# A change to a kernel

A Trainium2 kernel in raw Bass. Each change is traced through the code before it is run; then its result is given, and at the end why.

## The inputs

From the reference program:

~~~python
D_MODEL = 1024
BATCH = 1
SEQ = 256
DEPTH = 1
D_CONV = D_MODEL // 2
D_POOL = D_MODEL // 2
D_SC = D_MODEL // 2
CONV_A_K = 31
SC_K = 3
POOL_WINDOWS = (2, 4, 8, 16)
N_POOL_GROUPS = len(POOL_WINDOWS)
POOL_GROUP_DIM = D_POOL // N_POOL_GROUPS
POOL_OUT_DIM = D_MODEL // N_POOL_GROUPS
MAX_WINDOW = max(POOL_WINDOWS)
N_BRANCH = 3
PROJ_SPLITS = (D_CONV, 2 * D_CONV, 2 * D_CONV + D_POOL, 2 * D_CONV + D_POOL + D_SC,
               2 * D_CONV + D_POOL + 2 * D_SC, 2 * D_CONV + D_POOL + 3 * D_SC)
D_IN_PROJ = 2 * D_CONV + D_POOL + 3 * D_SC + N_BRANCH * D_MODEL
N_MEM = 256
XATTN_HEADS = 4
XATTN_HEAD_DIM = D_MODEL // XATTN_HEADS
MOE_GROUPS = 4
EXPERTS_PER_GROUP = 4
N_EXPERTS = MOE_GROUPS * EXPERTS_PER_GROUP
EXPERT_TOP_K = 2
D_EXPERT = D_MODEL // 4
EPS = 1e-6
GRID_W = 64
ATT_HEADS = 8
ATT_KV_HEADS = 2
ATT_HEAD_DIM = 64
ATT_Q_DIM = ATT_HEADS * ATT_HEAD_DIM
ATT_KV_DIM = ATT_KV_HEADS * ATT_HEAD_DIM
ATT_BLOCK = 128
ROPE_THETA = 10000.0
X_HEADS = 4
def setup_inputs(seed=0):
    out = dict(first_inputs(seed))
    for name, value in second_inputs(seed + 1).items():
        if name != "x":
            out[name + "_2"] = value
    return out
def setup_inputs(seed=0):
    import zlib
    import numpy as np
    out = dict(_drawn_inputs(seed))
    spreads = {}
    factors = {'pool_scale': 3.448,
     'norm_x_g': 8.0,
     'norm_mem_g': 3.503,
     'b_rg': 28.109,
     'b_re': 22.265,
     'q_norm_g_2': 8.0,
     'k_norm_g_2': 6.54,
     'conv_b_2': 3.912,
     'hg_lb_2': 2.778,
     'hg_out_norm_g_2': 3.006}
    for name, (base, spread) in spreads.items():
        noise = np.random.default_rng([zlib.crc32(name.encode()), seed]).standard_normal(out[name].shape)
        drawn = base * np.exp(spread * noise) if base else spread * noise
        out[name] = jnp.asarray(drawn.astype(out[name].dtype))
    for name, factor in factors.items():
        out[name] = (out[name] * factor).astype(out[name].dtype)
    return out
~~~

## The kernel

This version passes the check below. Parts that the changes do not touch are left out, as marked.

~~~python
from contextlib import ExitStack
import numpy as np
import concourse.bass as bass
from concourse import mybir
ALU = mybir.AluOpType
ACT = mybir.ActivationFunctionType
F32 = mybir.dt.float32
F32R = mybir.dt.float32r
BF16 = mybir.dt.bfloat16
I32 = mybir.dt.int32
AX_X = mybir.AxisListType.X
P = 128
T = 256
# ... lines 14 to 20 left out
UNITS = 4
EARLY = 2
SB = 3
STAT = 7
ACC = 4
# ... lines 26 to 29 left out
EXPERTS = 16
# ... lines 31 to 33 left out
QH = 8
# ... lines 35 to 46 left out
C_V2 = C_MOE + 3 * EXPERTS
# ... lines 48 to 79 left out
U_XO2 = U_ATT2 + 8
U_FFN = U_XO2 + 4
BY_COLUMNS = (7, 9)
# ... lines 83 to 92 stand in the diff
def slot_gate(p, i):
    return (0, 4, 1, 2 + i)[p]
def banks(p, i):
    return (4, 2, 4, 2 * i)[p]
FIRST_PASS = [sum(len(windows(p)) for p, _ in EXPERT_ORDER[:n]) for n in range(EXPERTS + 1)]
def gate_half(n):
# ... lines 99 to 110 stand in the diff
SUM_TILES = {0: (0, 2, 4, 6), 4: (0, 6), 5: (0, 2, 4, 6)}
def sum_tiles(k):
    return SUM_TILES.get(k, (0,))
# ... lines 114 to 121 left out
for _name, _n in (("mix_g", 8), ("pool_s", 8), ("x_g", 8), ("mem_g", 8), ("ffn_g", 8), ("f_g", 8),
# ... lines 123 to 127 left out
    _at += _n
# ... lines 129 to 131 left out
for _name, _n in (("ident", 128), ("rcnt", 4 * PADW), ("cos", T), ("sin", T), ("rot", 128),
# ... lines 133 to 135 left out
    _at += _n
# ... lines 137 to 139 left out
for _name, _n in (("slot", SLOTS), ("earlier", P), ("bias", 20), ("group", 4), ("tie", 4), ("row", 4)):
    MOE[_name] = _at
    _at += _n
NMOE = _at
def build(nc, stream, xt_in, memt_in, mem2t_in, small_in, const_in, mask_in, router_in, moe_in, gain_in, out_rows):
    ctx = ExitStack()
    with ctx:
        def sb(name, shape, dt=F32):
            return ctx.enter_context(nc.sbuf_tensor(name, shape, dt))
        def sem(name):
            return ctx.enter_context(nc.semaphore(name))
        psum = ctx.enter_context(nc.psum_tensor("psum", [P, 8, 512], F32))
# ... lines 152 to 180 left out
        WORK = 12800
        ACT_AT = 8192
        PAIR = DK * T
        LINE = 512
        X_AT = WORK + 8
        HID_AT = WORK + LINE // 4 + 5 * T
        Y_AT = X_AT + 2 * PAIR
# ... lines 188 to 192 left out
        def at(name, start, shape, dt):
            return nc.alloc_sbuf_tensor_at(name, shape, dt, offset=area_at + 4 * start)
        work = at("work", 0, [P, WORK], F32)
        xh, xl = (at(n, X_AT + i * PAIR, [P, DK, T], F32R) for i, n in enumerate(("xh", "xl")))
        yh, yl = (at(n, Y_AT + i * PAIR, [P, DK, T], F32R) for i, n in enumerate(("yh", "yl")))
        ypair = at("ypair", Y_AT, [P, 2 * PAIR], F32)
        slots = at("slots", 0, [P, 2, DK, SLOTS], F32R)
# ... lines 200 to 205 stand in the diff
        def f32(ap):
            return ap.bitcast(F32)
        def mc(name, n, i=0):
            return moe_const[:, MOE[name] + i:MOE[name] + i + n]
# ... lines 210 to 215 left out
        class Region:
            def __init__(self, start=0):
                self.at = start
            def __call__(self, *dims):
# ... lines 220 to 225 left out
                elif len(dims) == 3:
# ... lines 227 to 266 left out
        both = r(2, 2 * T)
# ... lines 268 to 353 left out
        half_done = sem("half_done")
# ... lines 355 to 366 left out
        x_new = sem("x_new")
# ... lines 368 to 431 left out
        gathered = sem("gathered")
        gather_act = sem("gather_act")
        gate_step = sem("gate_step")
# ... lines 435 to 440 stand in the diff
        low_copied = sem("low_rows_copied")
        both_added = sem("both_rows_added")
        hid_made = sem("hid_made")
# ... lines 444 to 446 left out
        y_hi = sem("y_hi")
        y_split = sem("y_split")
# ... lines 449 to 495 left out
            def upto(self, c):
                while self.next <= min(c, HALVES - 1):
                    self.issue(self.next, 0)
                    self.skip_to(self.next + 1)
# ... lines 500 to 518 left out
        def others_gathered(j):
            return 4 + OTHER_ORDER.index(j) + 1
        def other_by_act(j):
            return j < 8 or j % 2 == 0
        def other_taken(j):
            mine = [x for x in OTHER_ORDER if other_by_act(x) == other_by_act(j)]
            return 2 + mine.index(j) + 1
        def in_attention_order(heads, group, turn, out):
            for h in range(group):
                turn(h)
            for g in range(0, heads, group):
                if g + group < heads:
                    turn(g + group)
                out(g)
                for h in range(g + group + 1, min(g + 2 * group, heads)):
                    turn(h)
        def turn_units(u, heads, group, between=None):
            seq = []
            in_attention_order(heads, group, lambda h: seq.extend(["turn"] + ["between"] * (between[h] if between else 0)),
# ... lines 538 to 546 left out
        def _(sp):
            group_at = {}
            def load(c):
                if c in MOE_HALVES:
                    p, h = MOE_HALVES[c]
# ... lines 552 to 566 left out
            for c in range(RAW, HALVES):
                b = c - RAW
                if b in NATIVE:
                    sp.wait_ge(half_done, b + 1)
# ... lines 571 to 580 left out
        def _(pe):
# ... lines 582 to 601 left out
            def project(n, x):
                u = units.take()
                free_bank(u)
                for j in range(2):
                    c = 2 * n + j
                    wait_split(c)
                    columns(psum[:, u % UNITS, j * T:(j + 1) * T], SLOT[c], x).then_inc(half_done, 1)
            def project_rows(n, x):
                u = units.take()
                free_bank(u)
                for j in range(2):
                    c = 2 * n + j
                    wait_split(c)
                    for t in range(TT):
                        q = slice(t * P, (t + 1) * P)
                        for kk in range(DK // 2):
                            k = j * DK // 2 + kk
                            w = slice(kk * 256, (kk + 1) * 256)
                            last = three(psum[:, u % UNITS, t * 256:(t + 1) * 256], x[0][:, k, q], x[1][:, k, q],
                                         wh[:, SLOT[c], w], wl[:, SLOT[c], w], k == 0 and t == 0, k == DK - 1,
                                         skip_group_check=True)
                    last.then_inc(half_done, 1)
            def project_two(n, x, ready):
                u0 = units.take(2)
                free_bank(u0 + 1)
                for i, m, end in ((0, 0, 1), (1, 0, 1), (2, 0, 1), (0, 1, 2), (1, 1, 2), (2, 1, 2), (3, 0, 2),
# ... lines 628 to 638 left out
                    if m == 3:
                        last.then_inc(half_done, 1)
# ... lines 641 to 650 left out
            def native_two(n, u0):
# ... lines 652 to 668 left out
                for i in range(4):
                    if i == 1:
                        pe.wait_ge(x_new, 4 * 6)
# ... lines 672 to 676 left out
                    last.then_inc(half_done, 1)
            def project_mix_two(n):
# ... lines 679 to 695 left out
                for i in range(4):
# ... lines 697 to 701 left out
                    product(i, (2, 3), stop=True).then_inc(half_done, 1)
            def two_units(n, x, u0, wait_tile=None):
                def part(m, end=None):
# ... lines 705 to 707 left out
                    for i in range(4):
# ... lines 709 to 718 left out
                        if end == 4:
                            last.then_inc(half_done, 1)
# ... lines 721 to 763 left out
            def attention(base, heads, group, scores, values, between=None):
# ... lines 765 to 789 left out
                def out(g):
                    u = units.take()
                    free_bank(u)
                    pe.wait_ge(copied, base + g + group)
# ... lines 794 to 801 left out
                def rest():
# ... lines 803 to 823 left out
            def project_native(n, x, tile_ready=None, between=None):
                u = units.take()
                free_bank(u)
                for j in range(2):
# ... lines 828 to 839 left out
                    last.then_inc(half_done, 1)
                    if between and j == 0:
                        between()
            def native_rows(n, x, u):
                products = [(j, t, kk) for j in range(2) for t in range(TT) for kk in range(DK // 2)]
                def part(start, stop):
                    if start == 0:
                        free_bank(u)
                    for j, t, kk in products[start:stop]:
# ... lines 849 to 851 left out
                        last = matmul(psum[:, u % UNITS, t * 256:(t + 1) * 256], x[:, k, t * P:(t + 1) * P],
                                      raw[:, c % RAW, kk * 256:(kk + 1) * 256], k == 0 and t == 0, k == DK - 1,
                                      skip_group_check=True)
                        if t == TT - 1 and kk == DK // 2 - 1:
                            last.then_inc(half_done, 1)
# ... lines 857 to 890 left out
            for m in range(4):
                u = units.take()
                free_bank(u)
                for j in range(2):
                    last = matmul(psum[:, u % UNITS, j * T:(j + 1) * T],
                                  raw[:, (2 * C_POOL + 1) % RAW, m * 256 + j * P:m * 256 + (j + 1) * P], pT[:, m, :], True, True)
                    if m == 3:
                        last.then_inc(half_done, 1)
                if m < 3:
                    last.then_inc(pool_full, 1)
            for m in range(4):
                for i, (high, low, ready) in enumerate(((cy_h, cy_l, c_split), (ay_h, ay_l, a_split))):
# ... lines 903 to 907 left out
                    for j in range(2):
                        for k in range(4):
                            w = slice(k * 256 + j * P, k * 256 + (j + 1) * P)
                            last = three(psum[:, u % UNITS, j * T:(j + 1) * T], wh[:, SLOT[c], w], wl[:, SLOT[c], w],
                                         high[:, k, :], low[:, k, :], k == 0, k == 3)
                    last.then_inc(half_done, 1)
# ... lines 914 to 921 left out
            early, rest = attention(0, 4, 1, cross_scores, cross_values)
# ... lines 923 to 925 left out
            rest()
# ... lines 927 to 929 left out
            def key(start, stop):
                for i in range(start, stop):
# ... lines 932 to 937 left out
                    if k == DK - 1:
                        last.then_inc(half_done, 1)
# ... lines 940 to 962 left out
            def turn_x(t):
                q = slice(t * P, (t + 1) * P)
                for k in range(DK):
                    out = psum[:, turn_bank(t) + k // 4, (k % 4) * P:(k % 4 + 1) * P]
                    matmul(out, xh[:, k, q], ident_r[:], k % 4 == 0, False, skip_group_check=True)
                    last = matmul(out, xl[:, k, q], ident_r[:], False, True, skip_group_check=True)
# ... lines 969 to 975 left out
            matmul(psum[:, STAT, 0:4], mc("earlier", P), ohg[:, 0, :], True, True)
            matmul(psum[:, STAT, 4:8], ones, ohg[:, 0, :], True, False)
            matmul(psum[:, STAT, 4:8], mc("earlier", P), ohg[:, 1, :], False, True)
# ... lines 979 to 996 left out
            def gather_other(j):
                if j >= 4:
                    pe.wait_ge(gather_act if other_by_act(j - 4) else gather_dve, other_taken(j - 4))
                elif j == 3:
                    pe.wait_ge(gather_dve, 2)
                elif j == 0:
                    pe.wait_ge(act_free, act_count(U_K2))
                k = j // 2
                x = (turn_h, turn_l)[j % 2]
                for t in range(TT):
                    last = matmul(psum[:, j % 4, 0:SLOTS - P], x[:, t, k * P:(k + 1) * P], slot_of[:, t, P:SLOTS],
                                  t == 0, t == TT - 1)
                last.then_inc(gathered, 1)
            def gates_and_others():
                gather_other(3)
                for t in range(TT):
                    matmul(psum[:, 4, t * P:(t + 1) * P], dest[:, t:t + 1].to_broadcast([P, P]), ident, True, True)
                gather_other(0)
                pe.wait_ge(gates_ready, 1)
                for w in range(4):
# ... lines 1017 to 1021 left out
                    if w:
                        gather_other(w + 3)
                gather_other(7)
            pe.wait_ge(slot_rest, TT)
            gather_other(1)
            gather_other(2)
# ... lines 1028 to 1040 stand in the diff
                        if h == 3 and p == 3 and w == 3:
                            last.then_inc(first_done, 1)
                        for kk in range(2):
                            k = 2 * h + kk
                            col = slice(kk * 512, (kk + 1) * 512)
                            if p == 0:
                                last = two_products(psum[:, 6 + q % 2, :], slots[:, 0, k, 0:P],
                                                    wh[:, SLOT[c], col], wl[:, SLOT[c], col], k == 0, k == DK - 1)
                            else:
                                last = three(psum[:, 6 + q % 2, :], slots[:, 0, k, w * P:(w + 1) * P],
                                             slots[:, 1, k, w * P:(w + 1) * P], wh[:, SLOT[c], col], wl[:, SLOT[c], col],
                                             k == 0, k == DK - 1)
                    last.then_inc(half_done, 1)
            def turn_hidden(n, i=0):
                q = FIRST_PASS[n] + i
                rows = FEW if EXPERT_ORDER[n][0] == 0 else P
                pe.wait_ge(hid_made, q + 1)
                for f in range(2):
                    last = nc.tensor.transpose(psum[:, 6 + q % 2, f * P:f * P + rows],
                                               hid[0:rows, q % 2, f * P:(f + 1) * P], ident[0:rows, 0:rows])
                last.then_inc(hid_turned, 1)
            def expert_down(n, fs):
                p, j = EXPERT_ORDER[n]
                if n == 0:
                    pe.wait_ge(gates_taken, 1)
# ... lines 1066 to 1072 stand in the diff
                        for h in range(2):
                            col = slice(h * 512, (h + 1) * 512)
                            start, stop = j == 0 and f == 0 and p != 1, j == 3 and f == 1 and p != 1
                            if p == 0:
                                last = two_products(psum[:, banks(p, i) + h, :], hid_h[:, q % 4, f, :],
                                                    wh[:, SLOT[c], col], wl[:, SLOT[c], col], start, stop)
                            else:
                                last = three(psum[:, banks(p, i) + h, :], hid_h[:, q % 4, f, :], hid_l[:, q % 4, f, :],
# ... lines 1081 to 1120 stand in the diff
                def product(a, t, k, tok, w, c, half):
                    return matmul(psum[:, ACC + 2 * tok + half, :], a[:, t % 2, k, tok * P:(tok + 1) * P],
                                  w[:, SLOT[c], half * 512:(half + 1) * 512], False, False, skip_group_check=True)
                def down(c0, t, i):
# ... lines 1125 to 1135 left out
                    for k in range(2):
# ... lines 1137 to 1140 left out
                        last.then_inc(half_done, 1)
# ... lines 1142 to 1158 left out
                def turn_residual():
                    pe.wait_ge(x_new, 4 * 6)
# ... lines 1161 to 1166 left out
                def step(t, i):
                    c0 = 2 * (first_chunk + 2 + 3 * t)
                    for q in range(2):
                        u = u0 + 2 * t + q
                        pe.wait_ge(unit_free, i * UNITS + freed(U_FFN) + u - UNITS + 1 - U_FFN + q)
                        for j in range(2):
                            c = c0 + 2 * q + j
                            pe.wait_ge(low_ready, i * per_pass + split_count(c))
                            columns(psum[:, u % UNITS, j * T:(j + 1) * T], SLOT[c], xg).then_inc(half_done, 1)
# ... lines 1176 to 1187 left out
            pe.wait_ge(x_new, 12)
# ... lines 1189 to 1192 left out
            def level(i):
                h = 2 ** (i - 1) if i else 0
                for hp in range(2):
# ... lines 1196 to 1200 left out
                    for hd in (2 * hp, 2 * hp + 1):
                        for c in range(2):
# ... lines 1203 to 1205 left out
                            elif i < 8:
# ... lines 1207 to 1265 left out
            def fill(i, tokens=(0, 1)):
# ... lines 1267 to 1271 left out
                elif j == 0:
# ... lines 1273 to 1278 left out
                else:
                    for t in tokens:
                        for kk in range(DK // 2):
                            k = j * DK // 2 + kk
                            last = matmul(psum[:, STAT, t * 256:(t + 1) * 256], x[:, k, t * P:(t + 1) * P],
                                          raw[:, c % RAW, kk * 256:(kk + 1) * 256], k == 0 and t == 0, k == DK - 1,
                                          skip_group_check=True)
                if tokens[-1] == TT - 1:
                    last.then_inc(half_done, 1)
# ... lines 1288 to 1325 left out
            early, rest = attention(4, QH, 2, gqa_scores, gqa_values, beside_attention)
# ... lines 1327 to 1351 left out
            early, rest = attention(12, 4, 1, cross_scores, cross_values)
# ... lines 1353 to 1364 left out
        def _(act):
# ... lines 1366 to 1399 left out
            def out_units(k, chunk, unit, gain_name, beyond):
                for m in range(4):
                    high.upto(min(2 * (chunk + m) + 5, 2 * chunk + 7) if m < 3 else beyond)
                    act.wait_ge(half_done, 2 * (chunk + m) + 2)
# ... lines 1404 to 1406 left out
            def next_input(n, k, name, base):
                for m in range(4):
                    q = slice(2 * m, 2 * m + 2)
                    act.wait_ge(x_new, base + m + 1)
# ... lines 1411 to 1416 left out
            def round_high(c, i):
                act.wait_ge(landed[c % RAW], i * PASS_LANDED + 16 * (c // RAW + 1))
                if SLOT_BEFORE[c] is not None:
                    act.wait_ge(half_done, i * PASS + (SLOT_BEFORE[c] + 1))
                nc.scalar.copy(wh[:, SLOT[c], :], raw[:, c % RAW, :]).then_inc(hi_ready, 1)
            high = Splitter(round_high)
            def after(n):
                high.upto(2 * n + 1 + SPLIT)
# ... lines 1425 to 1430 left out
            high.upto(4)
# ... lines 1432 to 1434 left out
            high.upto(5)
# ... lines 1436 to 1442 left out
            def from_unit(n, u, out, f=ACT.Copy):
                after(n)
                act.wait_ge(half_done, 2 * n + 2)
# ... lines 1446 to 1464 left out
            def split_memory(i, pair, parts=range(4)):
                act.wait_ge(memn_ready, i + 1)
                for m in parts:
                    q = slice(2 * m, 2 * m + 2)
                    nc.scalar.copy(pair[:, q, :], memn[:, i, q, :]).then_inc(mem_hi, 1)
            act.wait_ge(half_done, 2 * C_K1)
            split_memory(0, xh)
# ... lines 1472 to 1485 left out
            high.upto(2 * C_MERGE + 1)
# ... lines 1487 to 1544 left out
            high.upto(2 * (C_MERGE + 3) + 1)
            from_unit(C_V1B, 43, vm[:, :, 768:1024])
            for n in range(C_WO, C_Q1):
                after(n)
                square_part(3, n - C_WO, xT, x_new, 0)
# ... lines 1550 to 1560 left out
            for n in range(C_XO1, C_K2):
                high.upto(min(2 * n + 5, 2 * C_K2 - 1))
                square_part(4, n - C_XO1, xT, x_new, 4)
# ... lines 1564 to 1577 left out
            def hidden_high(n, i=0):
                q = FIRST_PASS[n] + i
                rows = FEW if EXPERT_ORDER[n][0] == 0 else P
                act.wait_ge(hid_turned, q + 1)
                nc.scalar.copy(hid_h[:, q % 4, :, 0:rows],
# ... lines 1583 to 1589 stand in the diff
                                       psum[:, banks(p, i) + h, :].rearrange("p (o s) -> p o s", o=4)
                                       ).then_inc(y_hi, 1)
            def take_key(m):
                act.wait_ge(half_done, 2 * (C_K2 + m) + 2)
                nc.scalar.copy(kT[:, 2 * m:2 * m + 2, :], unit_view(U_K2 + m)).then_inc(act_free, 1)
            def take_first(i):
                act.wait_ge(gathered, i + 1)
                out, got = first_view(i)
                nc.scalar.copy(out, got).then_inc(gather_act, 1)
            def take_other(j):
                act.wait_ge(gathered, others_gathered(j))
                out, got = other_view(j)
                nc.scalar.copy(out, got).then_inc(gather_act, 1)
# ... lines 1603 to 1608 left out
            high.upto(2 * C_MOE)
# ... lines 1610 to 1612 left out
            high.upto(2 * C_MOE + 2)
            take_first(2)
            high.upto(2 * C_MOE + 3)
            take_key(0)
            take_other(1)
            take_other(2)
# ... lines 1619 to 1634 stand in the diff
                    expert_silu(FIRST_PASS[n + 1] - 1)
                high.upto(gate_half(n) + 7)
                if p == 0:
                    few_silu(q, j)
                if n == 0:
                    for i in range(4, 8):
                        take_other(i)
# ... lines 1642 to 1660 stand in the diff
                last = 2 * (first_chunk + 2 + 3 * (count - 1)) + 3
                assert high.next == 2 * (first_chunk + 2) + 4, (high.next, first_chunk)
                whole = passes if last < HALVES else passes - 1
# ... lines 1664 to 1666 left out
                high.skip_to(2 * (first_chunk + 2) + 4 + PASS * whole)
                for t in range(2 * whole, count - 1):
                    step(t, 0)
                high.skip_to(2 * (first_chunk + 2 + 3 * (count - 1)) + 4)
            squares(5, xT, x_new, 8)
# ... lines 1672 to 1676 left out
            for m in range(4):
                square_part(6, m, xT, x_new, 12)
# ... lines 1679 to 1707 left out
            def take_fill(n):
                act.wait_ge(half_done, 2 * (C_FILL + n) + 2)
# ... lines 1710 to 1722 left out
            def beside_attention(h):
# ... lines 1724 to 1727 left out
                elif h == 4:
                    high.upto(2 * C_WO2 + 1)
                elif h == 6:
# ... lines 1731 to 1733 left out
                    high.upto(2 * C_WO2 + 3)
# ... lines 1735 to 1751 left out
            high.upto(2 * C_Q2 + 3)
            next_input(0, 8, "pre_x_g", 16)
            act.wait_ge(half_done, 2 * C_V2B + 2)
# ... lines 1755 to 1765 left out
            high.upto(2 * C_FFN + 6)
# ... lines 1767 to 1789 left out
            high.upto(2 * C_FFN + 7)
# ... lines 1791 to 1797 left out
            for t in range(TT):
                for h in range(2):
                    m = 2 * t + h
                    act.wait_ge(sum_done, 4 + m + 1)
                    fn(sq_flat[:, 512 * m:512 * (m + 1)], psum[:, ACC + m, :], ACT.Square,
# ... lines 1803 to 1851 left out
        def _(dve):
# ... lines 1853 to 1860 left out
            def tt(out, a, b, op):
                return v.tensor_tensor(out, a, b, op)
# ... lines 1863 to 1865 left out
            rest = Splitter(subtract)
            def full(n):
                rest.upto(2 * n + 3)
                dve.wait_ge(half_done, 2 * n + 2)
# ... lines 1870 to 1895 left out
            def residual(chunk, name):
                for m in range(4):
# ... lines 1898 to 1905 left out
                    tt(q, unit_view(u), q, ALU.add).then_inc(x_new, 1)
# ... lines 1907 to 1910 left out
                    dve.wait_ge(x_new, upd[0])
# ... lines 1912 to 2026 left out
            def split_memory(i, h, l, parts=range(4)):
                for m in parts:
                    q = slice(2 * m, 2 * m + 2)
                    dve.wait_ge(mem_hi, 4 * i + m + 1)
                    last = tt(l[:, q, :], memn[:, i, q, :], f32(h[:, q, :]), ALU.subtract)
                    if m == 3:
                        last.then_inc(mem_split, 1)
# ... lines 2034 to 2073 left out
            for m in range(4):
# ... lines 2075 to 2083 left out
                tt(yl[:, q, :], merged[:, q, :], f32(yh[:, q, :]), ALU.subtract).then_inc(merged_ready, 1)
# ... lines 2085 to 2099 left out
            def attention(base, heads, group, scale, take_out, between=None, ahead=None):
# ... lines 2101 to 2127 left out
                def out(g):
                    dve.wait_ge(o_done, base + g + group)
# ... lines 2130 to 2136 left out
                def rest():
# ... lines 2138 to 2142 left out
                    in_attention_order(heads, group, turn, out)
                return (early, rest, invert) if between else (early, rest)
            def cross_out(h, u):
                q = slice(2 * h, 2 * h + 2)
                link(v.tensor_copy(yh[:, q, :], unit_view(u)))
                return tt(yl[:, q, :], unit_view(u), f32(yh[:, q, :]), ALU.subtract)
# ... lines 2149 to 2152 left out
            early, later = attention(0, 4, 1, 1.0 / 16, cross_out, ahead=lambda i: rest.upto(2 * C_XO1 + 2 + i))
# ... lines 2154 to 2177 left out
            for t in range(TT):
                last = v.scalar_tensor_tensor(lt[:, t, :], psum[:, 6, 20 * t:20 * (t + 1)], cols[:, 1, t:t + 1],
                                              mc("bias", 20), ALU.mult, ALU.add)
# ... lines 2181 to 2184 left out
            link(tt(eqp[:], lt[:, :, 0:4], b4(gmx[:]), ALU.is_equal))
            link(tt(eqp[:], eqp[:], prio, ALU.mult))
            link(v.tensor_reduce(eqm[:], eqp[:], AX_X, ALU.max))
            tt(ohg[:], eqp[:], b4(eqm[:]), ALU.is_equal).then_inc(groups_ready, 1)
# ... lines 2189 to 2197 left out
            link(v.scalar_tensor_tensor(size, count, 4.0, mc("tie", 4), ALU.mult, ALU.add))
# ... lines 2199 to 2201 left out
            link(tt(larger[:], mc("group", 4).unsqueeze(2).to_broadcast([P, 4, 4]),
                    rank.unsqueeze(1).to_broadcast([P, 4, 4]), ALU.is_equal))
            link(tt(larger[:], larger[:], mc("group", 4).unsqueeze(1).to_broadcast([P, 4, 4]), ALU.mult))
# ... lines 2205 to 2209 left out
            link(v.tensor_scalar(second, rank, 1.0, over, ALU.is_equal, ALU.mult))
            v.tensor_scalar(shared[:, 0:1], mc("row", 1, 3), over, None, ALU.is_lt)
            v.tensor_scalar(shared[:, 1:2], mc("row", 1, 3), over, None, ALU.is_ge)
# ... lines 2213 to 2217 left out
            for t in range(TT):
                v.tensor_scalar(slot_of[:, t, 0:P], mc("slot", P), dest[:, t:t + 1], None,
                                ALU.is_equal).then_inc(slot_ready, 1)
# ... lines 2221 to 2223 left out
            for t in range(TT):
                v.tensor_scalar(slot_of[:, t, P:SLOTS], mc("slot", SLOTS - P, P), dest[:, t:t + 1], None,
                                ALU.is_equal).then_inc(slot_rest, 1)
            def take_first(i):
                dve.wait_ge(gathered, i + 1)
                out, got = first_view(i)
                v.tensor_copy(out, got).then_inc(gather_dve, 1)
            def take_other(j):
                dve.wait_ge(gathered, others_gathered(j))
                out, got = other_view(j)
                v.tensor_copy(out, got).then_inc(gather_dve, 1)
            def best(values, top, chosen):
                link(v.tensor_reduce(top[:], values[:], AX_X, ALU.max))
                link(tt(eqp[:], values[:], b4(top[:]), ALU.is_equal))
                link(tt(eqp[:], eqp[:], prio, ALU.mult))
                link(v.tensor_reduce(eqm[:], eqp[:], AX_X, ALU.max))
                link(tt(chosen[:], eqp[:], b4(eqm[:]), ALU.is_equal))
# ... lines 2241 to 2245 left out
            rest.upto(2 * C_MOE)
            take_first(1)
            rest.upto(2 * C_MOE + 2)
            take_first(3)
            rest.upto(2 * C_MOE + 3)
# ... lines 2251 to 2276 left out
            def hidden_low(n, i=0):
                q = FIRST_PASS[n] + i
                few = EXPERT_ORDER[n][0] == 0
                turned = psum[:, 6 + q % 2, 0:T].rearrange("p (f s) -> p f s", f=2)
                dve.wait_ge(hid_hi, q + 1)
                if few:
                    low = tt(hid_h[:, q % 4, :, FEW:P], turned[:, :, 0:FEW], f32(hid_h[:, q % 4, :, 0:FEW]), ALU.subtract)
                else:
                    low = tt(hid_l[:, q % 4], turned, f32(hid_h[:, q % 4]), ALU.subtract)
                low.then_inc(hid_split, 1)
# ... lines 2287 to 2309 stand in the diff
                    dve.wait_ge(silu_done, q + 1)
                    if p == 0:
                        made = v.scalar_tensor_tensor(hid[0:FEW, q % 2, :], both[0:FEW, q % 2, T:2 * T],
                                                      gslot[0:FEW, g, j:j + 1], sg[0:FEW, q % 2, :], ALU.mult, ALU.mult)
                    else:
                        made = v.scalar_tensor_tensor(hid[:, q % 2, :], psum[:, 6 + q % 2, T:2 * T],
# ... lines 2316 to 2339 stand in the diff
                passes = (count - 1) // 2
                assert rest.next == 2 * (first_chunk + 2) + ahead, (rest.next, first_chunk)
                last = 2 * (first_chunk + 2 + 3 * (count - 1)) + 3
# ... lines 2343 to 2348 left out
                in_loop[0], in_loop[1] = before + 2 * whole, 0
                rest.skip_to(2 * (first_chunk + 2) + ahead + PASS * whole)
                return whole
            for m in range(4):
                dve.wait_ge(sum_done, m + 1)
                q = xT[:, 2 * m:2 * m + 2, :]
                tt(q, psum[:, ACC + m, :].rearrange("p (j t) -> p j t", j=2), q, ALU.add).then_inc(x_new, 1)
            upd[0] += 4
            rest.upto(2 * C_WIN2)
            copy_unit(C_V2, v_dst(0))
            recip(5)
            dve.wait_ge(rstd_ready, 6)
            for m in range(4):
# ... lines 2362 to 2364 left out
                last.then_inc(x_new, 1)
                upd[0] += 1
                dve.wait_ge(x_new, upd[0])
                gain("pre_mix_g", m)
                if m < 2:
                    rest.upto(2 * C_WIN2 + 2 + m)
# ... lines 2371 to 2411 left out
            for n, j0 in enumerate((4, 0, 2)):
# ... lines 2413 to 2415 left out
                row = psum[:, u % UNITS, 0:w * T].rearrange("p (a t) -> p a t", a=w)
                v.scalar_tensor_tensor(aqn[:, j0:j0 + w, :], row, sm("q_g" if j0 < 4 else "k_g"), aqk[:, j0:j0 + w, :],
# ... lines 2418 to 2420 left out
            for n, j0 in enumerate((4, 0, 2)):
# ... lines 2422 to 2425 left out
                row = psum[:, u % UNITS, 0:w * T].rearrange("p (a t) -> p a t", a=w)
                if n:
                    dve.wait_ge(roped, n)
                if j0 < 4:
                    tt(rtmp[:, 0:w, :], row, sin, ALU.mult).then_inc(unit_free, 1)
                    link(tt(aqk[:, j0:j0 + w, :], aqn[:, j0:j0 + w, :], cos, ALU.mult))
                    dve.wait_ge(unit_free, freed(u + 1))
                else:
                    tt(rtmp[:, 0:w, :], row, sin, ALU.mult)
# ... lines 2435 to 2475 left out
            def collect(i):
                if i:
                    dve.wait_ge(unit_free, freed(collected[0]))
                for hp in range(2):
# ... lines 2480 to 2489 left out
                    elif i < 8:
# ... lines 2491 to 2495 left out
            def split_mix(m):
                q = slice(2 * m, 2 * m + 2)
                dve.wait_ge(unit_free, freed(units.n))
                link(v.tensor_copy(yh[:, q, :], mix2[:, q, :]))
                tt(yl[:, q, :], mix2[:, q, :], f32(yh[:, q, :]), ALU.subtract).then_inc(mix_split, 1)
            def beside_attention(h):
# ... lines 2502 to 2509 left out
                if h == 5:
# ... lines 2511 to 2515 left out
                    rest.upto(2 * C_WO2 + 1)
# ... lines 2517 to 2528 left out
                if h == 7:
                    for hp in range(2):
# ... lines 2531 to 2538 left out
                        tt(yl[:, p, :], q, f32(yh[:, p, :]), ALU.subtract).then_inc(rec_ready, 1)
# ... lines 2540 to 2559 left out
            def post(k, y, taken, first, name=None, weights=None):
                n = BY_COLUMNS.index(k)
                row = psum[:, STAT, 0:T]
# ... lines 2563 to 2569 left out
                for m in range(4):
                    q = slice(2 * m, 2 * m + 2)
                    dve.wait_ge(taken, first + m)
                    if name and m == 0:
# ... lines 2574 to 2577 left out
                        v.nop().then_inc(x_new, 1)
                    else:
                        link(tt(y[:, q, :], y[:, q, :], two(row), ALU.mult))
                        tt(xT[:, q, :], xT[:, q, :], y[:, q, :], ALU.add).then_inc(x_new, 1)
# ... lines 2582 to 2624 left out
            def ffn_pad(f, half, c, i):
                u = U_FFN + 2 * f + half
                dve.wait_ge(half_done, i * PASS + (c + 2))
# ... lines 2628 to 2680 left out
    def put(name, a, at=0):
# ... lines 2682 to 2715 left out
    def units(at, w, order, c0=0, cut=halves):
# ... lines 2717 to 2745 left out
        both = np.concatenate([a["w_e_gate"][0, e], a["w_e_up"][0, e]], axis=1)
# ... lines 2747 to 2754 left out
    def put(name, x, at=0):
# ... lines 2756 to 2814 left out
~~~

## The check

Each version is built for the chip and then run in the instruction-level simulator with its race detector on. The run must end, and the outputs must be finite and agree with the reference within bounds. A version can fail by a data race, a semaphore race, a deadlock, NaN or inf, wrong values, a read of memory that it has not written, or a refusal by the build. The simulator fills memory that was never written with NaN and refuses most reads of bytes that still belong to an earlier tile.

## Change 1, to the kernel above

~~~diff
--- before.py
+++ after.py
@@ -83,10 +83,12 @@
 ACT_UNITS = frozenset((*range(3, 8), *range(10, 31), 43, U_K2, *range(U_WO2, U_V2B + 1), *range(U_XO2, U_FFN)))
 EXPERT_ORDER = tuple((p, j) for p, j in (
     (0, 0), (0, 1), (3, 0), (0, 2), (1, 0), (3, 1), (0, 3), (1, 1),
-    (1, 2), (3, 2), (1, 3), (2, 0), (2, 1), (2, 2), (2, 3), (3, 3)))
+    (1, 2), (3, 2), (1, 3), (2, 0), (2, 1), (3, 3), (2, 2), (2, 3)))
 SLOTS = 4 * P
 FEW = P // 2
-MEMORY_PARTS = (4, 5, 8, 9)
+MEMORY_PARTS = {5: (0, 1), 9: (2, 3)}
+SUMS = {0: 9, 3: 15, 2: 16}
+SUM_ORDER = (0, 2, 3, 1)
 OTHER_ORDER = (1, 2, 3, 0, *range(4, 16))
 def windows(p):
     return ((0,), (3,), (1,), (2, 3))[p]
@@ -99,12 +101,20 @@
     return 2 * C_MOE + (6 * n - 2 if n else 0)
 def down_half(n):
     return 2 * C_MOE + (6 * n + 8 if n < EXPERTS - 1 else 6 * n + 4)
+def mixed(n):
+    return EXPERT_ORDER[n][0] == 0 and n > 1 and EXPERT_ORDER[n - 1][0] == 3
+def gate_at(n, h):
+    return gate_half(n) + h + (1 if mixed(n) and h > 1 else 0)
+def down_at(n, f):
+    if n + 1 < EXPERTS and mixed(n + 1):
+        return gate_half(n + 1) + 2 + 3 * f
+    return down_half(n) + f
 MOE_HALVES = {}
 for _n, (_p, _j) in enumerate(EXPERT_ORDER):
     for _h in range(4):
-        MOE_HALVES[gate_half(_n) + _h] = (_p, 6 * _j + _h)
+        MOE_HALVES[gate_at(_n, _h)] = (_p, 6 * _j + _h)
     for _h in range(2):
-        MOE_HALVES[down_half(_n) + _h] = (_p, 6 * _j + 4 + _h)
+        MOE_HALVES[down_at(_n, _h)] = (_p, 6 * _j + 4 + _h)
 assert sorted(MOE_HALVES) == list(range(2 * C_MOE, 2 * C_V2))
 def act_count(u):
     return sum(x in ACT_UNITS for x in range(u + 1))
@@ -200,6 +210,7 @@
         turn_h, turn_l = (at(n, Y_AT + i * PAIR, [P, TT, D], F32R) for i, n in enumerate(("turn_h", "turn_l")))
         back = at("back", X_AT, [P, 4, T], F32R)
         hid_h, hid_l = (at(n, HID_AT + i * 1024, [P, 4, 2, P], F32R) for i, n in enumerate(("hid_h", "hid_l")))
+        dest_row = at("dest_row", X_AT + 3584, [P, T], F32)
         ident_r = at("ident_r", 11584, [P, P], F32R)
         act_h, act_l = (at(n, ACT_AT + i * 4 * T, [P, 2, 2, T], F32R) for i, n in enumerate(("act_h", "act_l")))
         router_h, router_l = (at(n, 10240 + i * DK * 20, [P, DK, 20], F32R) for i, n in enumerate(("router_h", "router_l")))
@@ -435,6 +446,7 @@
         gates_summed = sem("gates_summed")
         gates_taken = sem("gates_taken")
         slot_rest = sem("slot_rest")
+        back_ready = sem("back_ready")
         lsel_ready = sem("lsel_ready")
         gather_dve = sem("gather_dve")
         silu_done = sem("silu_done")
@@ -1028,13 +1040,16 @@
             def two_products(out, a, b_h, b_l, start, stop):
                 matmul(out, a, b_h, start, False)
                 return matmul(out, a, b_l, False, stop)
-            def up_and_gate(n):
+            def up_and_gate(n, hs=range(4)):
                 p, _ = EXPERT_ORDER[n]
-                for h in range(4):
-                    c = gate_half(n) + h
+                for h in hs:
+                    c = gate_at(n, h)
                     wait_split(c)
                     if n == 0:
                         pe.wait_ge((gather_act, gather_dve)[h % 2], 1 + h // 2)
+                    elif n == 2:
+                        pe.wait_ge(gather_act, other_taken(4 * h + 2))
+                        pe.wait_ge(gather_dve if h > 1 else gather_act, other_taken(4 * h + 3))
                     for q, w in enumerate(windows(p), FIRST_PASS[n]):
                         if h == 0 and q >= 2:
                             pe.wait_ge(hid_split, q - 1)
@@ -1066,7 +1081,7 @@
                 elif p == 2 and j == 0:
                     pe.wait_ge(y_split, 1)
                 for f in fs:
-                    c = down_half(n) + f
+                    c = down_at(n, f)
                     wait_split(c)
                     for i, q in enumerate(range(FIRST_PASS[n], FIRST_PASS[n + 1])):
                         pe.wait_ge(hid_split, q + 1)
@@ -1081,40 +1096,51 @@
                                              wh[:, SLOT[c], col], wl[:, SLOT[c], col], start, stop)
                     last.then_inc(half_done, 1)
             def scatter(w):
-                pe.wait_ge(y_split, max(w + 1, 2))
+                pe.wait_ge(y_split, SUM_ORDER.index(w) + 1)
                 for o in range(DK):
                     out = psum[:, ACC + o // 2, (o % 2) * T:(o % 2 + 1) * T]
                     for h in range(2):
                         last = matmul(out, slots[:, h, o, w * P:(w + 1) * P], back[:, w, :],
-                                      w == 0 and o % 2 == 0 and h == 0, w == 3 and h == 1, skip_group_check=True)
-                    if w == 3 and o % 2:
+                                      w == SUM_ORDER[0] and o % 2 == 0 and h == 0, w == SUM_ORDER[3] and h == 1,
+                                      skip_group_check=True)
+                    if w == SUM_ORDER[3] and o % 2:
                         last.then_inc(sum_done, 1)
             for n in range(EXPERTS):
                 p = EXPERT_ORDER[n][0]
-                if n == 2:
-                    pe.wait_ge(gather_act, other_taken(14))
-                    pe.wait_ge(gather_dve, other_taken(15))
-                up_and_gate(n)
                 if n == 0:
+                    up_and_gate(0)
                     gates_and_others()
                 elif n == 1:
+                    up_and_gate(1)
                     turn_hidden(0)
                     for j in range(8, 12):
                         gather_other(j)
-                    expert_down(0, (0,))
-                    for j in range(12, 16):
-                        gather_other(j)
+                    expert_down(0, (0, 1))
                     turn_hidden(1)
-                    expert_down(0, (1,))
+                elif mixed(n):
+                    up_and_gate(n, (0, 1))
+                    expert_down(n - 1, (0,))
+                    up_and_gate(n, (2, 3))
+                    expert_down(n - 1, (1,))
+                    turn_hidden(n)
                 else:
-                    expert_down(n - 1, (0,) if p else (0, 1))
+                    if n == 2:
+                        up_and_gate(2, (0,))
+                        for j in range(12, 16):
+                            gather_other(j)
+                        up_and_gate(2, (1, 2, 3))
+                    else:
+                        up_and_gate(n)
+                    few = EXPERT_ORDER[n - 1][0] == 0
+                    expert_down(n - 1, (0, 1) if few else (0,))
                     turn_hidden(n)
-                    if p:
+                    if not few:
                         expert_down(n - 1, (1,))
                     if p == 3:
                         turn_hidden(n, 1)
             expert_down(EXPERTS - 1, (0, 1))
-            for w in range(4):
+            pe.wait_ge(back_ready, 1)
+            for w in SUM_ORDER:
                 scatter(w)
             def steps(first_chunk, count, per_pass):
                 u0 = units.n
@@ -1583,7 +1609,7 @@
                                psum[:, 6 + q % 2, 0:T].rearrange("p (f s) -> p f s", f=2)[:, :, 0:rows]
                                ).then_inc(hid_hi, 1)
             def sum_high(p, n):
-                act.wait_ge(half_done, down_half(n) + 2)
+                act.wait_ge(half_done, down_at(n, 1) + 1)
                 for i, w in enumerate(windows(p)):
                     for h in range(2):
                         nc.scalar.copy(slots[:, 0, 4 * h:4 * h + 4, w * P:(w + 1) * P],
@@ -1619,16 +1645,25 @@
             fn(spare[:, 1:2], eps[:], ACT.Silu)
             for n, (p, j) in enumerate(EXPERT_ORDER):
                 q = FIRST_PASS[n]
+                if n in MEMORY_PARTS:
+                    high.upto(gate_half(n) + 4)
+                    split_memory(1, yh, MEMORY_PARTS[n])
+                for group, when in SUMS.items():
+                    if n == when:
+                        sum_high(group, max(i for i in range(n) if EXPERT_ORDER[i][0] == group))
                 if n == 0:
                     high.upto(gate_half(n) + 5)
                     take_other(3)
                     take_other(0)
-                else:
-                    high.upto(gate_half(n) + 6)
+                elif n == 2:
+                    high.upto(gate_half(n) + 4)
+                    take_other(12)
+                    take_other(14)
+                high.upto(gate_half(n) + 6)
                 if p == 3:
                     act.wait_ge(first_done, j + 1)
                     expert_silu(q)
-                act.wait_ge(half_done, gate_half(n) + 4)
+                act.wait_ge(half_done, gate_at(n, 3) + 1)
                 if p == 0:
                     copy_low(q, j)
                 else:
@@ -1642,19 +1677,15 @@
                     high.upto(gate_half(n) + 9)
                     hidden_high(0)
                 elif n == 1:
-                    for i in range(8, 16, 2):
-                        take_other(i)
+                    take_other(8)
+                    take_other(10)
                 if n:
                     hidden_high(n)
                 high.upto(gate_half(n) + 8)
                 if p == 3:
                     hidden_high(n, 1)
                 high.upto(gate_half(n) + 9)
-                if n and EXPERT_ORDER[n - 1] in ((0, 3), (2, 3)):
-                    sum_high(EXPERT_ORDER[n - 1][0], n - 1)
-                if n in MEMORY_PARTS:
-                    split_memory(1, yh, (MEMORY_PARTS.index(n),))
-            sum_high(3, EXPERTS - 1)
+            sum_high(2, EXPERTS - 1)
             high.upto(2 * C_V2 + 3)
             def loop_steps(first_chunk, count, step):
                 passes = (count - 1) // 2
@@ -2287,23 +2318,34 @@
             def sum_low(p):
                 for i, w in enumerate(windows(p)):
                     for h in range(2):
-                        dve.wait_ge(y_hi, 2 * w + h + 1)
+                        dve.wait_ge(y_hi, 2 * SUM_ORDER.index(w) + h + 1)
                         q = slots[:, :, 4 * h:4 * h + 4, w * P:(w + 1) * P]
                         last = tt(q[:, 1], psum[:, banks(p, i) + h, :].rearrange("p (o s) -> p o s", o=4),
                                   f32(q[:, 0]), ALU.subtract)
                     last.then_inc(y_split, 1)
             for n, (p, j) in enumerate(EXPERT_ORDER):
                 q0 = FIRST_PASS[n]
+                if n in MEMORY_PARTS:
+                    rest.upto(gate_half(n) + 4)
+                    split_memory(1, yh, yl, MEMORY_PARTS[n])
+                for group, when in SUMS.items():
+                    if n == when:
+                        sum_low(group)
+                if n == 2:
+                    rest.upto(gate_half(n) + 4)
+                    take_other(13)
+                    take_other(15)
                 rest.upto(gate_half(n) + 5)
                 if p == 0:
                     add_rows(q0, j)
                 if n == 0:
+                    rest.upto(gate_half(n) + 7)
                     dve.wait_ge(gates_summed, 1)
                     slot_gates = psum[:, 4, T:T + 16].rearrange("p (w e) -> p w e", w=4)
                     for i in range(2):
                         v.tensor_scalar(gslot[:, 3 + i, :], slot_gates[:, 3, :], shared[:, i:i + 1], None, ALU.mult)
                     link(v.tensor_copy(gslot[:, 0:3, :], slot_gates[:, 0:3, :]))
-                if p == 0 and n > 1:
+                elif p == 0:
                     rest.upto(gate_half(n) + 6)
                 for i, q in enumerate(range(q0, FIRST_PASS[n + 1])):
                     g = slot_gate(p, i)
@@ -2316,24 +2358,23 @@
                                                       gslot[:, g, j:j + 1], sg[:, q % 2, :], ALU.mult, ALU.mult)
                     made.then_inc(hid_made, 1)
                 if n == 0:
-                    for w in range(4):
-                        last = v.tensor_scalar(back[:, w, :], psum[:, 4, 0:T], mc("row", 1, w), None, ALU.is_equal)
-                    last.then_inc(gates_taken, 1)
+                    v.tensor_copy(dest_row[:], psum[:, 4, 0:T]).then_inc(gates_taken, 1)
                     rest.upto(gate_half(n) + 9)
                 elif n == 1:
-                    for i in range(9, 16, 2):
-                        take_other(i)
+                    take_other(9)
+                    take_other(11)
                 rest.upto(gate_half(n) + 6)
                 if p == 3:
                     hidden_low(n)
                 rest.upto(gate_half(n) + 7)
                 hidden_low(n, 1 if p == 3 else 0)
                 rest.upto(gate_half(n) + 9)
-                if n and EXPERT_ORDER[n - 1] in ((0, 3), (2, 3)):
-                    sum_low(EXPERT_ORDER[n - 1][0])
-                if n in MEMORY_PARTS:
-                    split_memory(1, yh, yl, (MEMORY_PARTS.index(n),))
-            sum_low(3)
+                if n == 2:
+                    dve.wait_ge(gates_taken, 1)
+                    for w in range(4):
+                        last = v.tensor_scalar(back[:, w, :], dest_row[:], mc("row", 1, w), None, ALU.is_equal)
+                    last.then_inc(back_ready, 1)
+            sum_low(2)
             units.take(1)
             assert units.n == U_V2, units.n
             def loop_steps(first_chunk, count, one, ahead):
~~~

### Trace

1. The hunks, in order.
- EXPERT_ORDER: (3,3) moves from n=15 to n=13; (2,2) and (2,3) become n=14 and n=15. MEMORY_PARTS, SUMS and SUM_ORDER are new.
- `mixed`, `gate_at`, `down_at` renumber chunk halves.
- `dest_row` is a new [P,256] F32 buffer at X_AT+3584; `back_ready` is a new semaphore.
- PE `up_and_gate` takes a subset `hs`, and at n=2 waits per h on gather_act and gather_dve.
- `expert_down` uses `down_at`. `scatter` waits on y_split by SUM_ORDER position, with start/stop moved to w=0 and w=1. The PE expert loop is reordered.
- ACT: `sum_high` wait, sums at n=9, n=15 and the end; gathers 12 and 14 move to n=2; memory split at n=5 and n=9.
- DVE: y_hi thresholds, sums, gathers 13 and 15, `dest_row` copy, and `back` built at n=2.

2. Do the halves still form a permutation in PE order? `mixed` holds at n=3 (after (3,0)) and n=6 (after (3,1)); n=14 is (2,2), so it is not mixed. Relative to 2*C_MOE, gate_half(3)=16: gates take 16, 17, 19, 20 and down_at(2) gives 18, 21. PE issues gates 0,1, down f=0, gates 2,3, down f=1, which is 16..21 in order. At n=1 the gates are 4..7 and down(0) is 8, 9; at n=2 the gates are 10..13 and down(1) is 14, 15. The last is down_half(15)=94, 95. half_done thresholds therefore name the right products.

3. Does `dest_row` land on live bytes? In words, X_AT=12808, so `dest_row` covers 16392..16647. HID_AT=12800+128+1280=14208; hid_h ends at 15232 and hid_l at 16256. Y_AT=16904. `back` covers 12808..13831. No overlap with these. It lies inside xl, as hid_l does; the `turn_x` products that read xl precede the gathers from turn_h/turn_l. DVE copies PSUM bank 4 into it, legal for that engine, and increments gates_taken. DVE waits `gates_taken, 1` before reading it at n=2, so the same-engine read is covered.

4. Does PE overwrite bank 4 before the gates are read? `expert_down(0)` waits gates_taken 1, which the `dest_row` copy raises after the `link`ed gslot copies. DVE issue alone would not prove the earlier reads had finished, but the increment follows them on a strict FIFO queue and the final copy reads the same bank. Nothing points to a fault here.

5. Can the gathers deadlock at n=2? The ACT list is 1,2,3,0,4,5,6,7,8,10,12,14, so other_taken(10)=12 and other_taken(14)=14. PE n=1 issues gathers 8..11; ACT takes 8, 10 and DVE 9, 11. PE n=2 runs h=0 (needs j=2 and 3), then gathers 12..15, whose `j-4` waits name 8..11, already taken at n=1. ACT first does `high.upto(gate_half(2)+4)`, half 14; its predecessor had reached gate_half(1)+9=13, so one half is new. SLOT_BEFORE of that half is left out. PE at h=3 needs 14 and 15. No cycle shows in the printed lines.

6. Are banks 0..3 free for the first p=3 down? Gathers 12..15 write banks 0..3. down(2) is issued in n=3, after up(2,h=3) has waited for other_taken(14) and (15). Those reads are finished.

7. Does p=1 accumulate inside p=3's group? banks(1)=2, 3, shared with window 3. p=3 j=0 is n=2 and opens; p=1 runs at n=4, 7, 8, 10; p=3 j=3 at n=13 closes. ACT's sum of group 3 at n=15 waits down_at(13,1)+1, issued in PE's n=14 turn. This order holds.

8. Do y_hi and y_split count correctly? ACT sums groups 0, 3, 2, windows w=0, then 2, 3, then 1. SUM_ORDER=(0,2,3,1). DVE's thresholds are 1,2 for w=0; 3,4 for w=2; 5,6 for w=3; 7,8 for w=1. y_split reaches 1, 2, 3, 4 for w=0, 2, 3, 1. The counts match the data each scatter reads from `slots`.

9. Do the counts also protect the banks that scatter writes? `scatter` writes `psum[:, ACC + o // 2, ...]` with ACC=4, so o=0..7 covers banks 4..7. Group 2's accumulator is `banks(p, i)` = `(4, 2, 4, 2 * i)[p]`, so p=2 owns banks 4 and 5. The old wait was `max(w + 1, 2)`: with the old order 0, 2, 3, the value 2 meant group 2's sum had been read out. The new one is `SUM_ORDER.index(w) + 1`, which is 1 for w=0.

10. Following the tail of PE: after the loop, `expert_down(EXPERTS - 1, (0, 1))` finishes (2,3), n=15, in banks 4 and 5. Then `back_ready` 1, raised at DVE n=2. Then scatter(0): y_split>=1, raised at DVE n=9. Both were met long before. The first matmul, o=0, h=0, has start true and writes bank 4 columns 0..255.

11. Is there another wait that keeps PE off? ACT's `sum_high(2, EXPERTS - 1)` waits half_done for down_at(15,1)+1, raised by that same last down product, then copies banks 4 and 5 to slots. DVE's `sum_low(2)` reads them again after y_hi 7 and 8. Nothing in `scatter(0)`, nor in `for w in SUM_ORDER`, waits for those reads; only scatter(1), last in the order, waits y_split 4. `expert_down` has `y_split, 1` for p=2 j=0, which protects group 0's sum, not group 2's.

12. So PE's start matmul into bank 4 and ACT's read of bank 4 become ready on the same event, the end of down(15). The same holds for bank 5 at o=2 and for DVE's later reads. The Trainium skill's PSUM page says TensorE writing while ScalarE or VectorE reads one bank and quadrant raises a collision rather than stalling. The sum of window 1 would also be overwritten with scattered output.

13. Remaining places. split_memory at n=5 and 9 writes yh/yl over turn_h/turn_l; gathers 12..15 ended at n=2. mem_hi rises in part order 0,1,2,3. `first_done` with j+1 follows p=3's order 0,1,2,3. Banks 6 and 7, the last hidden products, are read before hid_split, on which down(15) waits.

14. Forecast: the only fault found is the dropped lower bound in `scatter`. It is met on every schedule, since no edge orders PE's write of banks 4 and 5 after ACT's and DVE's reads of group 2. The race detector should report it at the first scatter; wrong values would follow from the same cause. No earlier deadlock shows in the printed lines.

Verdict before the run: it fails with a data race (chance of passing: 4 in 100).

### Result

The version failed with a data race.

~~~text
PsumBankConflict: PSUM bank conflict (core 0): Activation READ(psum) and the earlier PE WRITE(psum) both use PSUM bank 4, partitions 0-31, and nothing orders them: the earlier instruction is PE instruction #3176 and engine Activation is only synchronized with PE instructions through #3157.
Prior Instruction I-4958 :  PE Matmult out=[dt.float32@psum_set+2304:[[4096, 128], [1, 256]]] in=[dt.float32r@back_58_set+512:[[1024, 128], [1, 256]], dt.float32r@slots_55_set+768:[[8192, 128], [1, 128]]] start_tensor_calc=False stop_tensor_calc=False tile_size=(128, 128) tile_position=(0, 0) 
Current Instruction I-8204 : ACT TensorCopy wait:S[half_done]>=196 out=[dt.float32r@slots_55_set+128:[[8192, 128], [512, 4], [1, 128]]] in=[dt.float32@psum_set+2048:[[4096, 128], [1, 512]]]  update:S[y_hi]++1
~~~

## Trying a fix

Steps 9 to 12 found it. Back offset 512 and slots offset 768 in the PE line mark `scatter(2)`, o=1. Activation's line is `sum_high(2, EXPERTS - 1)` reading bank 4 into window 1. Even `y_split` 2 leaves that read unordered; only 4 covers it.

~~~diff
--- before.py
+++ after.py
@@ -1097,5 +1097,5 @@
                     last.then_inc(half_done, 1)
             def scatter(w):
-                pe.wait_ge(y_split, SUM_ORDER.index(w) + 1)
+                pe.wait_ge(y_split, len(SUM_ORDER))
                 for o in range(DK):
                     out = psum[:, ACC + o // 2, (o % 2) * T:(o % 2 + 1) * T]
~~~

The fourth `y_split` follows DVE's reads of banks 4 and 5, and those wait for `y_hi` 7 and 8 from ACT's copies, so every scatter write comes after both engines. Neither final sum waits for `scatter`, so no cycle arises; scatter order, start and stop flags and `sum_done` stay. The early windows now wait for the last sum. The remaining risk is a later fault that the stopped run never reached. Chance of passing: 88 in 100.

The patched version passed the check.

The run confirms that waiting for all four sums removes the reported conflict and uncovers no later failure; the patched version was not run on a chip. The patch cures the fault: the first product of `scatter(0)` already writes bank 4, so in the printed order no smaller `y_split` count would do. Products of the first three windows into banks 6 and 7 touch neither of group 2's banks, but as long as `scatter` writes banks 4..7 they could go ahead of the last sum only if it issued them before those into banks 4 and 5. No printed line shows the same slip elsewhere.

## Why change 1 failed

The deciding rule, from the Trainium skill's PSUM page, is that two engines on one bank and quadrant at once raise `PSUM_COLLISION` and spoil the data. Before the change, `max(w + 1, 2)` held every scatter until group 2, then second to be summed, had left its banks. The result on a chip can be harmed too, and window 1's sums can be overwritten before they are read.

The trace in hindsight. The forecast was right, by the right cause. Steps 9 to 12 decided it. Step 14's "at the first scatter" is false: the write named is in `scatter(2)`, the second, after all 16 matmuls of `scatter(0)`; that the first also conflicted is likely, as it writes the same banks under a lower bound. Step 4's "after the `link`ed gslot copies" overstates: one of the three gslot writes carries `link`. Step 1 calls `MEMORY_PARTS` new, but the kernel before the change has it as the tuple `(4, 5, 8, 9)`; the change makes it a dictionary. Its "start/stop moved to w=0 and w=1" is half false: the start flag was at `w == 0` before and stays there, since `SUM_ORDER[0]` is 0; only the stop flag and `sum_done` move, from w=3 to w=1. The halves, offsets and gather counts recount correctly. Step 5 left SLOT_BEFORE unseen; the patched version shares that gather order, which settles the doubt about a deadlock in the simulator.

To carry over. When a change reorders the groups that free PSUM banks, recheck every semaphore minimum whose value meant "that group has been read out", and list which accumulator still occupies each bank the next writer opens.
